# A change to a kernel

A Trainium2 kernel in Tile. Each change is traced through the code before it is run; then its result is given, and at the end why.

## The inputs

From the reference program:

~~~python
D_MODEL = 1024
BATCH = 1
SEQ = 256
DEPTH = 2
CHUNK = 64
Q_BLOCK = 128
HEAD_DIM = 64
MEM_LEN = 256
MEM_HEADS = 4
MEM_W = MEM_HEADS * HEAD_DIM
MIX_W = D_MODEL
BR_W = MIX_W - MEM_W
A_HEADS = BR_W // HEAD_DIM
B_HEADS = BR_W // (2 * HEAD_DIM)
LORA_W = 64
LORA_A = 64
N_A = DEPTH // 2
N_B = DEPTH - N_A
A_SHIFT = 3 * BR_W + LORA_W + LORA_A
A_IN = A_SHIFT + BR_W + 2 * MEM_W
B_IN = 2 * BR_W + 2 * MEM_W
NORM_EPS = 1e-6
LNX_EPS = 64e-5
DEPTH_2 = 1
N_META = 16
D_FF = 2816
RET_HEADS = 4
RET_DK = 256
RET_DV = 512
RET_CHUNK = 128
ATT_HEADS = 8
ATT_DH = 128
IDX_HEADS = 8
IDX_DH = 64
TOPK_MAX = 256
DSA_QBLOCK = 32
ROPE_THETA = 10000.0
EPS = 1e-6
RET_QK = RET_HEADS * RET_DK
RET_V = RET_HEADS * RET_DV
ATT_W = ATT_HEADS * ATT_DH
IDX_Q = IDX_HEADS * IDX_DH
IN_SPLITS = (RET_QK, RET_QK, RET_V, RET_V, ATT_W, ATT_W, ATT_W, IDX_Q, IDX_DH, IDX_HEADS, D_MODEL, D_MODEL)
D_IN = sum(IN_SPLITS)
_drawn_inputs = setup_inputs
def setup_inputs(seed=0):
    out = dict(first_inputs(seed))
    for name, value in second_inputs(seed + 1).items():
        if name != "x":
            out[name + "_2"] = value
    return out
def setup_inputs(seed=0):
    import zlib
    import numpy as np
    out = dict(_drawn_inputs(seed))
    spreads = {}
    factors = {'mem_norm': 7.294,
     'b_lam_q1': 2.758,
     'b_lam_k1': 4.443,
     'ffn1_norm_2': 8.0,
     'mix_norm_2': 5.692,
     'ffn2_norm_2': 21.468,
     'final_norm_2': 8.295}
    for name, (base, spread) in spreads.items():
        noise = np.random.default_rng([zlib.crc32(name.encode()), seed]).standard_normal(out[name].shape)
        drawn = base * np.exp(spread * noise) if base else spread * noise
        out[name] = __import__('jax').numpy.asarray(drawn.astype(out[name].dtype))
    for name, factor in factors.items():
        out[name] = (out[name] * factor).astype(out[name].dtype)
    return out
~~~

## The kernel

This version passes the check below. Parts that the changes do not touch are left out, as marked.

~~~python
import math
from contextlib import ExitStack, nullcontext
from itertools import islice
import numpy as np
import concourse.bass as bass
import concourse.tile as tile
from concourse import mybir
F32 = mybir.dt.float32
F32R = mybir.dt.float32r
I32 = mybir.dt.int32
AF = mybir.ActivationFunctionType
ALU = mybir.AluOpType
AX = mybir.AxisListType
PSUM = bass.MemoryType.PSUM
D = 1024
S = 256
NM = 16
T = S + NM
KT = 8
BIG = 1.0e37
KAPPA = 0.5 * math.exp(-0.5)
LAM_INIT = 0.8 - 0.6 * math.exp(-0.3)
EPS = 1e-6
LNX_EPS = 64e-5
ADD, MUL, SUB, MAX, MIN = ALU.add, ALU.mult, ALU.subtract, ALU.max, ALU.min
PV_SPEC = [
# ... lines 27 to 30 left out
PV = {}
# ... lines 32 to 35 left out
NPV = _o
RS = (0.2740662447456736, -1.1455030286913832, 1.3682845506009778, -1.824370273953474, 3.6487528783626475)
ENG = lambda nc: (nc.vector, nc.gpsimd)
ST = None
HI = (1000, 1000)
WN = [10, 0, 0, 0, 0]
PRE, PRE2 = (6,), ((7, "c"),)
MID = 4
KV3 = (0, 6, 1)
HP = (4, 2)
PX = ()
CAT = [0, 1, 2, 3, 6, 7, 4, 5]
def alibi_slopes(n):
    def pow2(m):
        start = 2.0 ** (-8.0 / m)
        return [start ** (i + 1) for i in range(m)]
    c = 2 ** int(math.floor(math.log2(n)))
    s = pow2(n) if c == n else pow2(c) + pow2(2 * c)[0::2][: n - c]
    return np.array(s, dtype=np.float32)
# ... lines 55 to 87 left out
    at = np.arange(T, dtype=f)
    def rope(d):
        inv = (f(10000.0) ** (-np.arange(0, d, 2, dtype=f) / f(d))).astype(f)
        ang = (at[None, :] * inv[:, None]).astype(f)
        return np.cos(ang).astype(f), np.sin(ang).astype(f)
# ... lines 93 to 102 left out
        def dm(k0, nk, q0, nq):
            k = (k0 + np.arange(nk))[:, None]
            q = (q0 + np.arange(nq))[None, :]
            df = q - k
            return np.where(df >= 0, np.exp(np.float64(log_g[h]) * np.maximum(df, 0)), 0.0).astype(f)
# ... lines 108 to 116 left out
CONST_SHAPES = {k: v.shape for k, v in make_consts().items()}
def both(*streams):
    live = [[g, total, 0.0] for g, total in streams]
    while live:
        s = min(live, key=lambda s: s[2] / s[1])
        try:
            c = next(s[0])
        except StopIteration:
            live.remove(s)
            continue
        s[2] += c
        yield c
def chain(*gens):
    for g in gens:
        yield from g
def weave(*streams):
    for _ in both(*streams):
        pass
class Net:
    def __init__(self, ctx, tc, a, out, taps=None):
# ... lines 137 to 139 left out
        pool = lambda name, bufs=1, **k: ctx.enter_context(tc.tile_pool(name=name, bufs=bufs, **k))
        self.cp = pool("consts")
        self.sp = pool("small", 4)
        self.tp = pool("temps", 2)
        self.hp = pool("acts")
        self.rp = pool("resid")
        self.pm = pool("psmm", 3, space=PSUM)
        self.n = 0
        self.tabs = {}
        self.early, self.hold = [], None
        self.pv = self.cp.tile([128, NPV], F32, name="pv")
        nc.scalar.dma_start(self.pv, a["pv"])
        self.ident = self.const("ident")
        self.ones = self.cp.tile([128, 128], F32, name="ones")
        nc.vector.memset(self.ones, 1.0)
        self.pick = self.cp.tile([128, 11], F32, name="pick")
        nc.gpsimd.memset(self.pick, 0.0)
        nc.gpsimd.memset(self.pick[:, 5:6], 1.0)
    def nm(self, s):
        self.n += 1
        return f"{s}_{self.n}"
    def const(self, name, pool=None, dt=F32):
        t = (pool or self.cp).tile([128, CONST_SHAPES[name][1]], dt, name="c_" + name, tag="c_" + name)
        self.nc.scalar.dma_start(t, self.a["c_" + name])
        return t
    def tap(self, name, ap):
        if name in self.taps:
            self.nc.sync.dma_start(self.taps[name], ap)
    def ps(self, name="ps", tag="g"):
        tag = tag if tag in self.banks else "g"
        return self.pg.tile([128, 512], F32, name=self.nm(name), tag=tag, bufs=self.banks[tag])
    def g(self, name, k):
        return self.pv[:, PV[name] + k: PV[name] + k + 1]
    def first(self, gen, offset=1000):
        while True:
            with self.tc.high_priority(offset=offset):
                try:
                    c = next(gen)
                except StopIteration:
                    return
            yield c
    def wraw(self, src, kn, m):
        raw = self.wps[0].tile([128, 8, 128], F32, name=self.nm("wraw"), tag="wraw", bufs=4)
        self.nc.sync.dma_start(raw[:, :kn, :m], src)
        return raw
    def wload(self, src, kn, m):
        nc = self.nc
        if self.early:
            return self.early.pop()
        raw = self.wraw(src, kn, m)
        i = self.nw % len(self.wps)
        self.nw += 1
        hi = self.wps[i].tile([128, 8, 128], F32R, name=self.nm("whi"), tag=f"whi{i}")
        lo = self.wps[i].tile([128, 8, 128], F32R, name=self.nm("wlo"), tag=f"wlo{i}")
        nc.scalar.copy(hi[:, :kn, :m], raw[:, :kn, :m])
        hold = self.hold[1] if self.hold and self.nw > self.hold[0] else None
        with self.tc.issue_after(hold) if hold else nullcontext():
            nc.vector.tensor_sub(lo[:, :kn, :m], raw[:, :kn, :m], hi[:, :kn, :m].bitcast(F32))
        return hi, lo
    def proj(self, w, j, x, c0=0, c1=S, m=128, ks=None, tag=None):
        nc = self.nc
        src = self.a[w]
        first, last = ks or (0, src.shape[2])
        K = last - first
        ps = self.ps("pmm", tag) if tag else self.pm.tile([128, 512], F32, name=self.nm("pmm"), tag="mm")
        o = ps[:m, 0:c1 - c0]
        n = -(-K // 8)
        base, ext = divmod(K, n)
        k0, done = first, 0
        for i in range(n):
            kn = base + (1 if i < ext else 0)
            hi, lo = self.wload(src[j, :, k0:k0 + kn, :], kn, m)
            for k in range(kn):
                xh, xl = x[k0 + k]
                nc.tensor.matmul(o, hi[:, k, :m], xh[:, c0:c1], start=(done == 0), stop=False)
                nc.tensor.matmul(o, hi[:, k, :m], xl[:, c0:c1], start=False, stop=False)
                done += 1
                nc.tensor.matmul(o, lo[:, k, :m], xh[:, c0:c1], start=False, stop=(done == K))
            k0 += kn
        return o
    def split(self, pool, x, n, tag, scale=None, lotag=None):
        nc = self.nc
        hi = pool.tile([128, n], F32R, name=self.nm(tag + "h"), tag=tag + "h", bufs=1)
        lo = pool.tile([128, n], F32R, name=self.nm(tag + "l"), tag=lotag or tag + "l", bufs=1)
        if scale is None:
            nc.scalar.copy(hi, x)
            nc.vector.tensor_sub(lo, x, hi[:].bitcast(F32))
        else:
            nc.scalar.activation(hi, x, AF.Copy, scale=scale)
            nc.vector.scalar_tensor_tensor(lo, x, scale, hi[:].bitcast(F32), MUL, SUB)
        return hi, lo
    def mm(self, out, lhsT, rhs, start=True, stop=True):
        return self.nc.tensor.matmul(out, lhsT, rhs, start=start, stop=stop)
    def warm(self, n, after=None, tag="g"):
        if n:
            ps = self.ps("warm", tag)
            with self.tc.issue_after(after.ins) if after else nullcontext():
                for _ in range(n):
                    self.mm(ps[:, 0:128], self.ones, self.ones)
    def rsqrt(self, x, shape, tag):
        nc = self.nc
        p, n = shape
        mk = lambda s, dt=F32: self.sp.tile([128, n], dt, name=self.nm(tag + s), tag=f"rsq{s}{n}")[:p]
# ... lines 243 to 259 left out
    def toks(self, n):
        return [(i, t0, min(128, n - t0)) for i, t0 in enumerate(range(0, n, 128))]
    def sums(self, acc, k, x, n, last=KT - 1, tag=None, eng=None):
        nc = self.nc
        if tag is None and k == 0:
            sq = self.tp.tile([128, T], F32, name=self.nm("acc"), tag="acc", bufs=1)[:, :n]
        else:
            sq = self.tp.tile([128, T], F32, name=self.nm("sq"), tag="sq")[:, :n]
# ... lines 268 to 279 left out
    def rms(self, acc, n, d=D, tag="rn"):
# ... lines 281 to 288 left out
        xs = self.sp.tile([128, len(tt)], F32, name=self.nm("xs"), tag="xs%d" % len(tt))
# ... lines 290 to 294 left out
    def spread(self, rs, n, hold=None):
        nc = self.nc
        dg = self.tp.tile([128, T], F32, name=self.nm("dg"), tag="dg", bufs=1)
        ps = self.ps()
        for i, t0, tn in self.toks(n):
            r = nc.vector.tensor_scalar(dg[:tn, t0:t0 + tn], self.ident[:tn, :tn], rs[:tn, i:i + 1], None, MUL)
            if hold is not None:
                self.hold = (self.nw + hold, r.ins)
            self.mm(ps[:, t0:t0 + tn], self.ones[:tn, :], dg[:tn, t0:t0 + tn])
        return ps[:, :n]
    def row(self, rs, n, tag, pool=None, hold=None):
        t = (pool or self.hp).tile([128, T], F32, name=self.nm(tag), tag=tag)[:, :n]
        self.nc.scalar.copy(t, self.spread(rs, n, hold))
        return t
    def gained(self, pool, k, x, g, n, tag, at=None):
        nc = self.nc
        if at:
            hi, lo = at(k)
        else:
            hi = pool.tile([128, n], F32R, name=self.nm(tag + "h"), tag=f"{tag}{k}h", bufs=1)
            lo = pool.tile([128, n], F32R, name=self.nm(tag + "l"), tag=f"{tag}{k}l", bufs=1)
        nc.scalar.activation(hi, x, AF.Copy, scale=g)
        nc.vector.scalar_tensor_tensor(lo, x, g, hi[:, :].bitcast(F32), MUL, SUB)
        return hi, lo
    def next_norm(self, gname, g0, n, tag=None):
        r = self.h = dict(parts=[], acc=[], n=n)
        def after(k, sums=True):
            x = self.xt[k][:, T - n:T]
            r["parts"].append(self.gained(self.hp, k, x, self.g(gname, g0 + k), n, "h"))
            if sums:
                self.sums(r["acc"], k, x, n, tag=tag)
        self.after = after
    def normed(self, hold=None):
        n = self.h["n"]
        with self.tc.high_priority(offset=HI[0]):
            rs = self.rms(self.h["acc"], n)
            return self.h["parts"], rs, self.row(rs, n, "hrow", hold=hold)
    def transpose(self, out, in_):
        p = in_.shape[0]
        b = in_.base_partition() if hasattr(in_, "base_partition") else 0
        self.nc.tensor.transpose(out, in_, self.ident[b:b + p, b:b + p])
    def gate(self, pool, ps, row, tag, bufs=1):
        nc = self.nc
        n = ps.shape[1]
        x = self.tp.tile([128, S], F32, name=self.nm("gx"), tag="gx")[:, :n]
        nc.vector.tensor_mul(x, ps, row)
        th = self.tp.tile([128, S], F32, name=self.nm("th"), tag="th")[:, :n]
        nc.scalar.activation(th, x, AF.Tanh, scale=0.5)
        sg = pool.tile([128, n], F32, name=self.nm(tag), tag=tag, bufs=bufs)
        nc.vector.scalar_tensor_tensor(sg, th, 1.0, x, ADD, MUL)
        return sg
    def mem_load(self, mp, k, what):
        t = mp.tile([128, S], F32, name=self.nm("mem"), tag="mem", bufs=3)
        self.nc.sync.dma_start(t, self.a["memT"][:, k, :])
        return t
    def mem_kv(self, l, pool, mp, kv, tag=None, at=None):
        nc = self.nc
        mk, xs = [], []
# ... lines 353 to 364 left out
        for j in range(2):
            ps = self.proj(f"w_mem_kv{l}", j, mk, tag=tag)
            t = pool.tile([128, S], F32, name=self.nm("mkF"), tag=f"mkF{l}{j}")
# ... lines 368 to 370 left out
        vT = kv["v"] = [pool.tile([128, 256], F32, name=self.nm("mvT"), tag=f"mvT{l}{i}") for i in range(2)]
        for j in range(2):
            ps = self.proj(f"w_mem_kv{l}", 2 + j, mk, tag=tag)
            t = self.tp.tile([128, S], F32, name=self.nm("mvF"), tag="gx")
# ... lines 375 to 382 left out
    def mem_attn(self, q, kv, gate, pool, res, tmp, tag="mcat"):
        nc = self.nc
        kF, vT = kv["k"], kv["v"]
        for j in range(2):
            es = {}
            for half in range(2):
                t0 = 128 * half
                mx = self.sp.tile([128, 2], F32, name=self.nm("mx"), tag="mx")
                sm = self.sp.tile([128, 2], F32, name=self.nm("sm"), tag="smx")
                pss = [self.ps("pms", "a"), self.ps("pms", "a")]
                for e in range(2):
                    pr = slice(64 * e, 64 * e + 64)
                    self.mm(pss[e][:, 0:256], q[j][pr, t0:t0 + 128], kF[j][pr, :])
                    nc.vector.tensor_reduce(mx[:, e:e + 1], pss[e][:, 0:256], AX.X, MAX)
                nc.vector.tensor_scalar(mx, mx, -0.125, None, MUL)
                for e in range(2):
                    ex = es[half, e] = tmp(8 * j + 2 * half + e)
                    nc.scalar.activation(ex, pss[e][:, 0:256], AF.Exp, bias=mx[:, e:e + 1], scale=0.125,
                                         accum_out=sm[:, e:e + 1])
                nc.vector.reciprocal(sm, sm)
                for e in range(2):
                    nc.vector.tensor_scalar(es[half, e], es[half, e], sm[:, e:e + 1], None, MUL)
                yield 0.9
            pTs = []
            for e in range(2):
                pt = self.ps("pmt", "b")
                for i in range(2):
                    for half in range(2):
                        self.transpose(pt[:, 256 * i + 128 * half:256 * i + 128 * half + 128],
                                       es[half, e][:, 128 * i:128 * i + 128])
                for i in range(2):
                    pT = tmp(8 * j + 4 + 2 * e + i)
                    (nc.vector.tensor_copy if i else nc.scalar.copy)(pT, pt[:, 256 * i:256 * i + 256])
                    pTs.append(pT)
                yield 0.9
            po = self.ps("pmo", "b")
            for e in range(2):
                h = 2 * j + e
                for i in range(2):
                    self.mm(po[64 * e:64 * e + 64, 0:256], vT[i][:, 64 * h:64 * h + 64], pTs[2 * e + i], i == 0, i == 1)
            y = self.tp.tile([128, S], F32, name=self.nm("ym"), tag="th")
            nc.vector.tensor_mul(y, po[:, 0:256], gate[j])
            res[6 + j] = self.split(pool, y, S, f"{tag}{6 + j}", scale=0.5)
            yield 1.8
    def out_start(self, l, cat, ks, nj):
        ys = self.ys = []
        for j in range(nj):
            y = self.hp.tile([128, S], F32, name=self.nm("yo"), tag=f"h{j}l")
            self.nc.scalar.copy(y, self.proj(f"w_out{l}", j, [cat[k] for k in CAT[:ks]], ks=(0, ks)))
            ys.append(y)
            yield 0.32 * ks
    def out_proj(self, l, cat, ks, mid=()):
# ... lines 435 to 437 left out
        for j in range(KT):
# ... lines 439 to 441 left out
            else:
                ys.append(self.hp.tile([128, S], F32, name=self.nm("yo"), tag=f"h{j}l"))
# ... lines 444 to 449 left out
        for k in range(KT):
            t = self.tp.tile([128, S], F32, name=self.nm("pn"), tag="pn", bufs=2)
            nc.vector.scalar_tensor_tensor(t, ys[k], self.g("post_norm", 8 * l + k), b, MUL, MUL)
            (nc.vector if k in PX else nc.gpsimd).tensor_add(self.xr[k], t, self.xr[k])
            self.after(k)
    def pool(self, es, name, side="left", space=None):
        kw = dict(space=space) if space else dict(side=side)
        return es.enter_context(self.tc.tile_pool(name=name, bufs=1, reuse_waits="tile", **kw))
    def layer0(self, kvs):
        nc = self.nc
        with ExitStack() as es:
            lp = self.pool(es, "l0")
            mk = self.maker(lp)
            core, prep, memp = ExitStack(), ExitStack(), ExitStack()
# ... lines 464 to 470 left out
            gate, qm, gm, cat = {}, [], [], {}
            def gates(js):
                for j in js:
                    gate[j] = self.gate(lp, self.proj("a_w_in", 19 + j, hn), row, f"gate{j}")
                    yield 2.6
            def memq():
                for j in range(2):
                    t = mk(f"qm{j}", [128, S])
                    nc.vector.tensor_mul(t, self.proj("a_w_in", 25 + j, hn), row)
                    qm.append(t)
                    yield 2.6
                for j in range(2):
                    gm.append(self.gate(lp, self.proj("a_w_in", 27 + j, hn), row, f"gm{j}"))
                    yield 2.6
            def join(g):
                for j in (2 * g, 2 * g + 1):
                    pt = self.ps("pyt")
                    for hf in range(2):
                        self.transpose(pt[:, 128 * hf:128 * hf + 128],
                                       catf[g][:, hf, 2 * (j % 2):2 * (j % 2) + 2, :].rearrange("p a b -> p (a b)"))
                    y = self.tp.tile([128, S], F32, name=self.nm("yb"), tag="pn")
                    nc.vector.scalar_tensor_tensor(y, pt[:, 0:S], self.g("lnx_w", j), bsum[j], MUL, ADD)
                    nc.vector.scalar_tensor_tensor(y, y, self.g("lnx_b", j), gate[j], ADD, MUL)
                    hi = mk(f"bv{j}", [128, S], F32R)
                    lo = mk(f"gate{j}", [128, S], F32R)
                    nc.scalar.activation(hi, y, AF.Copy, scale=0.5)
                    nc.vector.scalar_tensor_tensor(lo, y, 0.5, hi[:].bitcast(F32), MUL, SUB)
                    cat[j] = (hi, lo)
                    yield 0.5
            R = [{"Y": catf[g]} for g in range(3)]
            prep_ = lambda g: self._rwkv_prep(st, g, bsum, R[g])
            sub = lambda g: self._rwkv_sub(st, g, R[g])
            keys = lambda g, h: self._rwkv_keys(st, g, h, R[g])
            pre = lambda g, h: self._rwkv_pre(st, g, h, R[g])
            solve = lambda g, h: self.first(self._rwkv_solve(st, g, h, R[g]))
            norm = lambda g: self._rwkv_norm(st, R[g])
            kp = lambda g, h: chain(keys(g, h), pre(g, h))
            ksp = lambda g: chain(keys(g, 0), sub(g), pre(g, 0))
            weave((prep_(0), 24))
            weave((chain(keys(0, 0), sub(0)), 10), (prep_(1), 24))
            weave((chain(pre(0, 0), both((solve(0, 0), 6), (kp(0, 1), 8)), solve(0, 1), norm(0)), 24), (sub(1), 6),
                  (prep_(2), 24))
            prep.close()
# ... lines 514 to 517 left out
            def at(k):
                if k < 2:
                    t = p1.tile([128, 2, S], F32R, name=self.nm("m"), tag=f"ar{k}", bufs=3)
                    return t[:, 0, :], t[:, 1, :]
                if k < 6:
                    return [p1.tile([128, S], F32R, name=self.nm("m"), tag=old[2 * k - 4 + i], bufs=3) for i in range(2)]
                return [mp.tile([128, S], F32R, name=self.nm("m"), tag=f"m{2 * k + i}") for i in range(2)]
            kv0 = self.mem_kv(0, kvp, mp, self.kv[0], at=at)
            attn = self.mem_attn(qm, self.kv[0], gm, mp, cat, lambda n: p1.tile(
                [128, S], F32, name=self.nm("mtmp"), tag=old[n % 8], bufs=3))
            weave((chain(keys(1, 0), pre(1, 0), both((solve(1, 0), 6), (kp(1, 1), 8))), 24), (sub(2), 6),
                  (chain(gates((0, 1, 2)), join(0), gates((3, 4, 5))), 18))
            weave((chain(solve(1, 1), norm(1)), 7), (chain(keys(2, 0), pre(2, 0)), 14),
                  (chain(memq(), kv0), 24))
            weave((chain(both((solve(2, 0), 6), (kp(2, 1), 8)), join(1)), 14), (attn, 12))
            weave((self.first(chain(solve(2, 1), norm(2), join(2))), 8), (attn, 10))
            weave((self.out_start(0, cat, 4, 8), 20))
            core.close()
            self.wps = self.wps + [self.pool(es, "weights1")]
            kv1 = self.mem_kv(1, kvp, self.pool(es, "memp1"), self.kv[1], "c")
            for _ in range(KT):
                next(kv1)
# ... lines 540 to 543 left out
            self.hk = self.normed(0)
            weave((kv1, 10))
            memp.close()
    def maker(self, pool):
        return lambda tag, shape, dt=F32, bufs=1: pool.tile(shape, dt, name=self.nm(tag), tag=tag, bufs=bufs)
    def psc(self, name="psc"):
        return self.ps(name, "c")
    def _rwkv_setup(self, mk, mk2, hn):
        nc = self.nc
        p2c = dict(ind2=2, ind2T=128, bones=128)
        c = {}
        for n, w in p2c.items():
# ... lines 556 to 564 left out
        MKT = []
        for h in range(8):
            t = mk(f"MK{h}", [128, 512])
            nc.gpsimd.memset(t, 0.0)
            MKT.append(t)
        S1 = mk("S1", [128, 2, 128])
        nc.gpsimd.memset(S1, 0.0)
        st = dict(c=c, half_pv=half_pv, MKT=MKT, nmk=0, S1=S1, hn=hn, mk=mk, mk2=mk2)
        ps = self.proj("a_w_in", 18, hn)
        st["ps"] = {j: self.proj("a_w_in", j, hn, tag="c") for j in PRE}
# ... lines 575 to 584 left out
        st.update(wdad=wdad, tw=tw)
        return st
    def _shifted(self, st, jt, dst, ps=None):
        nc, mk = self.nc, st["mk2"]
        if ps is None:
            ps = st["ps"].pop(jt, None) or self.proj("a_w_in", jt, st["hn"])
        z = mk("shz", [128, S + 1], bufs=2)
        nc.gpsimd.memset(z[:, 0:1], 0.0)
        nc.vector.tensor_mul(z[:, 1:S + 1], ps, st["row"])
        d = mk("shd", [128, S])
        nc.gpsimd.tensor_sub(d, z[:, 0:S], z[:, 1:S + 1])
        nc.vector.scalar_tensor_tensor(dst, d, self.g("mu", jt), z[:, 1:S + 1], MUL, ADD)
    def _rwkv_prep(self, st, g, bsum, R=None):
        nc = self.nc
        mk, mk2 = st["mk"], st["mk2"]
        c, half_pv = st["c"], st["half_pv"]
        v3 = lambda t: t[:].rearrange("p (h t) -> p h t", h=2)
        fx = mk("fx", [128, 4], bufs=3)
        vT = [mk(f"vT{i}", [128, 256], bufs=3) for i in range(2)]
        btT, ktT = mk("btT", [128, 256], bufs=3), mk("ktT", [128, 256], bufs=3)
        AR = [mk(f"ar{jj}", [128, 2, 2, 128], bufs=3) for jj in range(2)]
        bt = [mk(f"bt{jj}", [128, 2, 128], bufs=3) for jj in range(2)]
        kt = [mk(f"kt{jj}", [128, 2, 128], bufs=3) for jj in range(2)]
        R.update(AR=AR, bt=bt, kt=kt, vT=vT, btT=btT, ktT=ktT, fx=fx)
# ... lines 609 to 611 left out
        nc.scalar.dma_start(w2a2[64:128, :], self.a["a_a2"][:, gs])
        kF, ta, lx, li, kp = ([mk2(f"{n}{jj}", sh) for jj in range(2)] for n, sh in (
            ("kF", [128, S]), ("ta", [128, S]), ("lx", [128, 2, 130]), ("li", [128, 2, 128]), ("kp", [128, S])))
        pst = self.ps("pkn")
        for jj in range(2):
            j = 2 * g + jj
            self._shifted(st, 6 + j, kF[jj])
            sq = self.tp.tile([128, T], F32, name=self.nm("sq"), tag="sq")[:, :S]
# ... lines 620 to 623 left out
        xs = self.sp.tile([128, 8], F32, name=self.nm("xk"), tag="xk", bufs=2)
        nc.vector.tensor_scalar(xs, pst[:, 0:8], 1e-12, None, MAX)
        rk = self.rsqrt(xs[:], (128, 8), "rk")
        for jj in range(2):
# ... lines 628 to 631 left out
            th = self.tp.tile([128, S], F32, name=self.nm("thw"), tag="th")
            nc.scalar.activation(th, ps[:, 0:S], AF.Tanh, bias=half_pv[:, j:j + 1], scale=0.5)
            cs = mk2("cs", [128, 2, 130])
            nc.gpsimd.memset(cs[:, :, 0:1], 0.0)
            for half in range(2):
                nc.vector.tensor_tensor_scan(cs[:, half, 1:129], th[:, 128 * half:128 * half + 128],
                                             self.ones, 0.0, ADD, ADD)
            bm = self.sp.tile([128, 2, 2], F32, name=self.nm("bm"), tag="bm")
            nc.gpsimd.tensor_scalar(bm[:, :, 0:1], cs[:, :, 64:65], KAPPA, None, MUL)
            nc.gpsimd.tensor_scalar(bm[:, :, 1:2], cs[:, :, 64:65], -KAPPA, None, MUL)
            for half in range(2):
                nc.scalar.activation(lx[jj][:, half, 0:129], cs[:, half, 0:129], AF.Exp,
                                     bias=bm[:, half, 0:1], scale=-KAPPA)
                nc.scalar.activation(li[jj][:, half, :], cs[:, half, 1:129], AF.Exp,
                                     bias=bm[:, half, 1:2], scale=KAPPA)
            nc.gpsimd.tensor_sub(fx[:, jj:jj + 1], cs[:, 0, 128:129], cs[:, 0, 64:65])
            nc.gpsimd.tensor_add(fx[:, jj:jj + 1], fx[:, jj:jj + 1], cs[:, 1, 64:65])
            nc.scalar.activation(fx[:, jj:jj + 1], fx[:, jj:jj + 1], AF.Exp, scale=-KAPPA)
            ps2 = self.ps("pla")
# ... lines 651 to 653 left out
        for jj in range(2):
# ... lines 655 to 669 left out
            nc.vector.tensor_scalar(t1, ta[jj], half_pv[:, 12 + j:13 + j], half_pv[:, 18 + j:19 + j], MUL, ADD)
            nc.gpsimd.tensor_mul(kp[jj], t1, kF[jj])
            nc.vector.tensor_mul(kt[jj], v3(kp[jj]), li[jj])
            yield 1.0
        for jj in range(2):
# ... lines 675 to 678 left out
            bs = mk2("ka", [128, S])
            nc.gpsimd.tensor_mul(bs, rF, kp[jj])
            bj = mk2("bj", [128, 128])
            nc.scalar.activation(bj, c["bones"], AF.Copy, scale=self.g("r_k", j))
# ... lines 683 to 687 left out
            self._shifted(st, 12 + j, v)
            nc.gpsimd.tensor_mul(bsum[j], bsum[j], v)
            pt = self.ps("pvt")
            for i in range(2):
# ... lines 692 to 698 left out
    def _rwkv_sub(self, st, g, R):
        nc = self.nc
        mk, c = st["mk"], st["c"]
        AR, bt = R["AR"], R["bt"]
        pcs = [self.psc("pdg0"), self.psc("pdg1")]
        for e in range(2):
            pr = slice(64 * e, 64 * e + 64)
            for half in range(2):
                for jj in range(2):
                    a = half * 2 + jj
                    for q in range(4):
                        tq = slice(32 * q, 32 * q + 32)
                        self.mm(pcs[e][tq, 32 * a:32 * a + 32], AR[jj][pr, half, 0, tq], bt[jj][pr, half, tq])
        cm = mk("ysq", [128, 8, 64])[:].rearrange("p a b -> p (a b)")[:, 0:256].rearrange("p (a s) -> p a s", a=8)
        for e in range(2):
            nc.vector.tensor_mul(cm.rearrange("p (a e) s -> p e a s", e=2)[:, e],
                                 pcs[e][:, 0:128].rearrange("p (a s) -> p a s", a=4),
                                 c["m32"][:, None, :].to_broadcast([128, 4, 32]))
        yield 3.0
        cd = mk("X", [128, 16, 32])
        nc.gpsimd.memset(cd, 0.0)
        nc.vector.tensor_add(cd[:, :, 0:8].rearrange("p s h -> p h s"), cm[:, :, 0:16], cm[:, :, 16:32])
        ct = mk("ct", [128, 512])
        nc.vector.transpose(ct, cd[:].rearrange("p a b -> p (a b)"))
        ctv = ct[:].rearrange("p (a b c) -> p a b c", a=16, b=2)
        X = mk("X", [128, 16, 2, 16])
        Xf = X[:].rearrange("p a b c -> p (a b c)")
        nc.gpsimd.memset(Xf, 0.0)
        for b in range(2):
            nc.gpsimd.memset(Xf[:, 16 * b:16 * b + 33 * 15 + 1:33], 1.0)
        for i in range(15):
            n = 15 - i
            tm = mk("tm", [128, 128])[:, 0:n * 2 * (i + 1)].rearrange("p (i b s) -> p i b s", i=n, b=2)
            av = ctv[:, i, :, i + 1:16].rearrange("p b i -> p i b")[:, :, :, None].to_broadcast([128, n, 2, i + 1])
            xv = X[:, i:i + 1, :, 0:i + 1].to_broadcast([128, n, 2, i + 1])
            nc.vector.tensor_mul(tm, av, xv)
            nc.vector.tensor_add(X[:, i + 1:16, :, 0:i + 1], X[:, i + 1:16, :, 0:i + 1], tm)
            if i % 5 == 4:
                yield 1.5
        xt = mk("xt", [128, 512], bufs=2)
        nc.vector.transpose(xt, Xf)
        R["xt"] = xt[:].rearrange("p (t h) -> p t h", t=16)
        yield 0.5
    def _rwkv_keys(self, st, g, half, R):
        nc, c = self.nc, st["c"]
        AR, bt, kt = R["AR"], R["bt"], R["kt"]
        MK = R["MK", half] = []
        for i in range(4):
            jj, pr = i // 2, slice(64 * (i % 2), 64 * (i % 2) + 64)
            ps = self.psc("pA")
            self.mm(ps[:, 0:128], AR[jj][pr, half, 0, :], bt[jj][pr, half, :])
            self.mm(ps[:, 128:256], bt[jj][pr, half, :], AR[jj][pr, half, 1, :])
            self.mm(ps[:, 256:512], kt[jj][pr, half, :], AR[jj][pr, half, :, :])
            m = st["MKT"][st["nmk"] % 8]
            st["nmk"] += 1
            nc.vector.copy_predicated(m, c["maskA"], ps)
            MK.append(m)
            yield 0.9
    def _rwkv_pre(self, st, g, half, R):
        nc, mk, c = self.nc, st["mk"], st["c"]
        h_ = lambda t, i: t[:, 128 * i:128 * i + 128]
        MK = R["MK", half]
        DT = mk("DT", [128, 4, 8, 16], bufs=2)
        nc.vector.tensor_mul(DT, R["xt"][:, :, 4 * half:4 * half + 4].rearrange("p t h -> p h t")[:, :, None, :]
                             .to_broadcast([128, 4, 8, 16]),
                             c["blk"][:, None, :, None].to_broadcast([128, 4, 8, 16]))
        dt = [DT[:, i, :, :].rearrange("p a b -> p (a b)") for i in range(4)]
        def four(tag, f, bufs):
            ps = self.psc("pL")
            for i in range(4):
                self.mm(h_(ps, i), *f(i))
            t = mk(tag, [128, 512], bufs=bufs)
            nc.scalar.copy(t, ps)
            return [h_(t, i) for i in range(4)]
        l = four("Ln", lambda i: (dt[i], MK[i][:, 0:128]), 2)
        yield 0.9
        lt = four("Lt", lambda i: (MK[i][:, 0:128], dt[i]), 2)
        yield 0.9
        l2 = four("Ln", lambda i: (lt[i], l[i]), 2)
        yield 0.9
        lt2 = four("LLt", lambda i: (l[i], lt[i]), 2)
        yield 0.9
        lt4 = four("LLLL", lambda i: (l2[i], lt2[i]), 2)
        yield 0.9
        R["F", half] = (dt, lt4, lt2, lt)
    def psw(self, name):
        return self.ps(name, "w")
    def _rwkv_solve(self, st, g, half, R):
        nc, mk, S1 = self.nc, st["mk"], st["S1"]
        o_ = lambda ps, i: ps[:, 64 * i:64 * i + 64]
        AR, btT, ktT, fx, Y = R["AR"], R["btT"], R["ktT"], R["fx"], R["Y"]
        MK, vt = R["MK", half], R["vT"][half]
        ps = self.psw("pX")
        for i in range(4):
            if half and i % 2 == 0:
                self.mm(ps[:, 64 * i:64 * i + 128], AR[i // 2][:, half, 0, :], S1[:, i // 2, :], True, False)
            self.mm(o_(ps, i), MK[i][:, 256:384], o_(vt, i), half == 0, half == 0 or i % 2 == 1)
        W = mk("W1", [128, 256])
        nc.scalar.copy(W, ps[:, 0:256])
        yield 0.9
        for s in range(4):
            ps = self.psw("pW")
            for i in range(4):
                self.mm(o_(ps, i), R["F", half][s][i], o_(W, i))
            W2 = mk(f"W{s % 2}", [128, 256])
            if s == 0:
                nc.scalar.copy(W2, ps[:, 0:256])
            else:
                nc.vector.tensor_add(W2, W, ps[:, 0:256])
            W = W2
            yield 0.7
        if half == 0:
            ps = self.psw("pS")
            for i in range(4):
                p0 = 64 * (i % 2)
                o = ps[p0:p0 + 64, 64 * (i // 2):64 * (i // 2) + 64]
                self.mm(o, o_(btT, i), o_(W, i), True, False)
                self.mm(o, o_(ktT, i), o_(vt, i), False, True)
            for e in range(2):
                pr = slice(64 * e, 64 * e + 64)
                nc.vector.tensor_mul(S1[pr, :, pr], ps[pr, 0:128].rearrange("p (j v) -> p j v", j=2),
                                     fx[pr, 0:2, None].to_broadcast([64, 2, 64]))
        ps = self.psw("pY")
        for i in range(4):
            if half and i % 2 == 0:
                self.mm(ps[:, 64 * i:64 * i + 128], AR[i // 2][:, half, 1, :], S1[:, i // 2, :], True, False)
            self.mm(o_(ps, i), MK[i][:, 128:256], o_(W, i), half == 0, False)
            self.mm(o_(ps, i), MK[i][:, 384:512], o_(vt, i), False, half == 0 or i % 2 == 1)
        nc.scalar.copy(Y[:, half].rearrange("p a b -> p (a b)"), ps[:, 0:256])
        yield 1.5
    def _rwkv_norm(self, st, R):
        nc, mk, Y = self.nc, st["mk"], R["Y"]
        Yh = Y[:].rearrange("p a b c -> p (a b) c")
        mean = self.sp.tile([128, 8], F32, name=self.nm("mean"), tag="mean", bufs=2)
        nc.vector.tensor_reduce(mean, Yh, AX.X, ADD)
        nc.vector.tensor_scalar(mean, mean, -1.0 / 64, None, MUL)
        nc.vector.tensor_add(Yh, Yh, mean[:, :, None].to_broadcast([128, 8, 64]))
        ysq = mk("ysq", [128, 8, 64])
        nc.scalar.activation(ysq, Yh, AF.Square)
        var = self.sp.tile([128, 8], F32, name=self.nm("var"), tag="var", bufs=2)
        nc.vector.tensor_reduce(var, ysq, AX.X, ADD)
        nc.vector.tensor_scalar(var, var, 1.0 / 64, LNX_EPS, MUL, ADD)
        rs = self.rsqrt(var[:], (128, 8), "rv")
        nc.vector.tensor_mul(Yh, Yh, rs[:, :, None].to_broadcast([128, 8, 64]))
        yield 0.1
    def layer1(self):
        with ExitStack() as es:
            cat = self._layer1(self.pool(es, "l1"))
            self.next_norm("ffn1", 0, T)
            self.out_proj(1, cat, 6)
    def _layer1(self, lp):
        nc = self.nc
        mk = self.maker(lp)
# ... lines 852 to 855 left out
        def parts(ks):
            for k in ks:
                hn.append(self.gained(lp, k, self.xr[k], self.g("pre_norm", 8 + k), S, "m"))
        pr = self.sp.tile([128, 4], F32, name=self.nm("lam"), tag="lam", bufs=1)
# ... lines 860 to 863 left out
        nlam = self.sp.tile([128, 4], F32, name=self.nm("nlam"), tag="nlam", bufs=1)
# ... lines 865 to 869 left out
        O = [mk(f"bO{i}", [128, 6, 128]) for i in range(2)]
        osq = self.sp.tile([128, 12], F32, name=self.nm("osq"), tag="osq", bufs=1)
        def kvp(j):
            return self.kvps[j] if j in self.kvps else self.proj("w_kv", j, hk)
# ... lines 874 to 887 left out
        def query(j):
            t = mk(f"bq{j}", [128, S])
            nc.vector.tensor_mul(t, self.proj("b_w_in", j, hn), row)
            qF.append(t)
            yield 2.6
        def attend(h):
            at = []
            pss = [self.ps("pbs", "a") for c in range(2)]
            for half in range(2):
                nk = 128 * (half + 1)
                bias = alibi[:, 384 * h + 128 * half:384 * h + 128 * half + nk]
                nmx = self.sp.tile([128, 2], F32, name=self.nm("nmx"), tag="nmx")
                sm = self.sp.tile([128, 2], F32, name=self.nm("smb"), tag="smb")
# ... lines 901 to 932 left out
        def heads(hs):
            for h in hs:
                if h < 5:
                    yield from query(h + 1)
                if h < 4:
                    yield from kv(h + 2)
                yield from self.first(attend(h))
                if h in (2, 4, 5):
                    with self.tc.high_priority(offset=1000):
                        scales(*{2: (0, 3), 4: (3, 5), 5: (5, 6)}[h])
        def scales(h0, h1):
            n = 2 * (h1 - h0)
            xs = self.sp.tile([128, n], F32, name=self.nm("xo"), tag=f"xo{n}", bufs=1)
            nc.vector.tensor_scalar(xs, osq[:, 2 * h0:2 * h1], 1.0 / 128, EPS, MUL, ADD)
            r = self.rsqrt(xs[:], (128, n), "ro")
            nc.vector.tensor_scalar(r, r, 0.5 * (1.0 - LAM_INIT), None, MUL)
            for h in range(h0, h1):
                ro[h] = r[:, 2 * (h - h0):2 * (h - h0) + 2]
        def join(j):
            pt = self.ps("pby", "b")
            for half in range(2):
                o = mk("on", [128, 128], bufs=2)
                nc.vector.tensor_scalar(o, O[half][:, j, :], ro[j][:, half:half + 1], None, MUL)
                self.transpose(pt[:, 128 * half:128 * half + 128], o)
            y = mk("yb", [128, S], bufs=2)
            nc.vector.scalar_tensor_tensor(y, pt[:, 0:S], self.g("subln", 0), gate[j], MUL, MUL)
            cat[j] = self.split(lp, y, S, f"bcat{j}")
            yield 0.5
        def gates(js):
            for j in js:
                gate[j] = self.gate(lp, self.proj("b_w_in", 6 + j, hn), row, f"bgate{j}")
                yield 2.6
        def memq():
            for j in range(2):
                t = mk(f"bqm{j}", [128, S])
                nc.vector.tensor_mul(t, self.proj("b_w_in", 12 + j, hn), row)
                qm.append(t)
                yield 2.6
            for j in range(2):
                gm.append(self.gate(lp, self.proj("b_w_in", 14 + j, hn), row, f"bgm{j}"))
                yield 2.6
# ... lines 974 to 977 left out
        weave((heads(range(6)), 57),
              (chain(memq(), self.first(self.mem_attn(qm, self.kv[1], gm, lp, cat, lambda n: lp.tile(
# ... lines 980 to 985 left out
    def ffn(self, n, c0, wg, wu, wd, nxt):
# ... lines 987 to 989 left out
        with self.tc.tile_pool(name=self.nm("ffn"), bufs=1, reuse_waits="tile") as fp:
# ... lines 991 to 1014 left out
    def rope_pair(self, p1, p2, cols, rt, o1, o2):
        nc = self.nc
        n = p1.shape[1]
        c, s = rt[:, cols], rt[:, T + cols.start:T + cols.stop]
        t = [self.mt.tile([128, T], F32, name=self.nm("rt"), tag=f"rt{i}", bufs=2)[:, :n] for i in range(2)]
        nc.vector.tensor_mul(t[0], p1, c)
        nc.vector.tensor_mul(t[1], p2, s)
        nc.vector.tensor_sub(o1, t[0], t[1])
        t = [self.mt.tile([128, T], F32, name=self.nm("rt"), tag=f"rt{i}", bufs=2)[:, :n] for i in range(2)]
        nc.vector.tensor_mul(t[0], p2, c)
        nc.vector.tensor_mul(t[1], p1, s)
        nc.vector.tensor_add(o2, t[0], t[1])
    def rope_in(self, ps, cols, rt, base, hd, out):
# ... lines 1028 to 1031 left out
        t = self.mt.tile([128, T], F32, name=self.nm("rt"), tag="rt0", bufs=2)[:, :n]
        u = self.mt.tile([128, T], F32, name=self.nm("rt"), tag="rt1", bufs=2)[:, :n]
# ... lines 1034 to 1039 left out
    def mixer(self):
        with ExitStack() as es:
            pool = lambda name: es.enter_context(self.tc.tile_pool(name=name, bufs=1, reuse_waits="tile"))
            self._mixer(pool)
    def _mixer(self, pool):
# ... lines 1045 to 1047 left out
        mk = self.maker(mp)
        rt, dec, adm = (self.tabs[j] for j in (5, 8, 11))
        hn, rs, row = self.normed(3)
        def tables(ii):
            for i in ii:
                nc.vector.tensor_mul(rt[:, T * i:T * i + T], rt[:, T * i:T * i + T], row)
# ... lines 1054 to 1056 left out
        W = dict(rq=0, rk=8, rv=16, rg=32, aq=48, ak=56, av=64, iq=72, gr=76, ga=84)
        def pj(nm, j, cols):
            return self.proj("w_in", W[nm] + j, hn, cols.start, cols.stop)
        yr = []
        KQ = ((0, 128, 16, 0, 256), (128, 128, 128, 256, 144), (256, 16, 256, 400, 16))
        with self.tc.tile_pool(name="ret", bufs=1, reuse_waits="tile") as rp:
# ... lines 1063 to 1082 left out
            def ret_mix(h, kF, qF, vT):
                sT = []
                for i, (k0, kn, q0, d0, nq) in enumerate(KQ):
                    ps = self.ps("prs")
                    for e in range(2):
                        self.mm(ps[:kn, 0:nq], kF[e][:, k0:k0 + kn], qF[e][:, q0 - NM:q0 - NM + nq], e == 0, e == 1)
                    t = mr(f"sT{i}", [kn, nq], bufs=2)
                    nc.vector.scalar_tensor_tensor(t, ps[:kn, 0:nq], 1.0 / 16, dec[:kn, 416 * h + d0:416 * h + d0 + nq],
                                                   MUL, MUL)
                    sT.append(t)
                acc, ys = [], []
                for vj in range(4):
                    ps = self.ps("pry")
                    for i, (k0, kn, q0, d0, nq) in enumerate(KQ):
                        self.mm(ps[:, q0 - NM:q0 - NM + nq], vT[i][:, 128 * vj:128 * vj + 128], sT[i], i == 0, i == 2)
                    y = mr(f"ry{vj}", [128, S], bufs=2)
# ... lines 1099 to 1105 left out
            def ret_gate(h, ys):
                for vj in range(4):
                    j = 4 * h + vj
                    sg = self.gate(mp, pj("rg", j, real), rrow, "rsg", bufs=2)
                    t = mr("ryg", [128, S], bufs=2)
                    nc.vector.tensor_mul(t, ys[vj], sg)
                    yr.append(self.split(mp, t, S, f"yr{j}", scale=0.5))
# ... lines 1113 to 1139 left out
        for half in range(2):
# ... lines 1141 to 1154 left out
            for r in range(8):
                m8 = self.sp.tile([128, 8], F32, name=self.nm("m8"), tag="m8")
# ... lines 1157 to 1164 left out
        AK = ((0, 16), (16, 128), (144, 128))
# ... lines 1166 to 1182 left out
        def attend(h, akF, aqF):
            es_ = []
            for half in range(2):
# ... lines 1186 to 1188 left out
                nmx = self.sp.tile([128, 1], F32, name=self.nm("nmx"), tag="anm")
                sm = self.sp.tile([128, 1], F32, name=self.nm("asm"), tag="asm")
# ... lines 1191 to 1214 left out
        def sig(nme, j):
            x = self.tp.tile([128, S], F32, name=self.nm("gx"), tag="gx")
            nc.vector.tensor_mul(x, pj(nme, j, real), rrow)
            t = self.tp.tile([128, S], F32, name=self.nm("gt"), tag="th")
            nc.scalar.activation(t, x, AF.Tanh, scale=0.5)
            return t
        def ret_out(j):
            t = mk(f"m{j}", [128, S])
            g = sig("gr", j)
            nc.vector.scalar_tensor_tensor(t, g, 1.0, self.proj("w_ret", j, yr), ADD, MUL)
            m1.append(t)
# ... lines 1226 to 1241 left out
    def final_norm(self):
# ... lines 1243 to 1245 left out
        self.fo = [fp.tile([128, D], F32, name=f"fo{i}") for i in range(2)]
        def after(k):
            t = fp.tile([128, S], F32, name=f"fx{k}", tag="fx", bufs=2)
            nc.scalar.activation(t, self.xr[k], AF.Copy, scale=self.g("final", k))
            self.sums(self.facc, k, self.xr[k], S)
            ps = self.ps("pf")
            for half in range(2):
                self.transpose(ps[:, 128 * half:128 * half + 128], t[:, 128 * half:128 * half + 128])
            for half in range(2):
                (nc.vector.tensor_copy if half else nc.scalar.copy)(
                    self.fo[half][:, 128 * k:128 * k + 128], ps[:, 128 * half:128 * half + 128])
        self.after = after
    def finish(self):
        nc = self.nc
        rs = self.rms(self.facc, S)
        for half in range(2):
            for c in range(2):
                o = self.fo[half][:, 512 * c:512 * c + 512]
                if c:
                    nc.scalar.activation(o, o, AF.Copy, scale=rs[:, half:half + 1])
                else:
                    nc.vector.tensor_scalar(o, o, rs[:, half:half + 1], None, MUL)
                (nc.scalar if c else nc.sync).dma_start(
                    self.out[0, 128 * half:128 * half + 128, 512 * c:512 * c + 512], o)
    def run(self, upto=99):
# ... lines 1271 to 1273 left out
        warm = self.sp.tile([128, 1], F32, name="warm", bufs=1)
# ... lines 1275 to 1277 left out
        for k in range(0, KT, 2):
            t = self.rp.tile([128, 2, T], F32, name=f"x{k}", tag=f"x{k}")
            self.xt += [t[:, i, :] for i in range(2)]
            nc.sync.dma_start(t, self.a["xT"][:, k:k + 2, :])
        self.xr = [t[:, NM:T] for t in self.xt]
        self.next_norm("pre_norm", 0, S)
        for k in range(KT):
            self.after(k, False)
        with ExitStack() as es:
            self.pg, self.banks = self.pool(es, "ps0", space=PSUM), dict(g=2, c=2, w=1)
            self.warm(WN[0], tag="w")
            self.layer0(kvs)
        self.wps = self.wps[:2] + [self.pool(self.ctx, "weights2")]
        if upto >= 1:
            with ExitStack() as es:
                self.pg, self.banks = self.pool(es, "ps1", space=PSUM), dict(g=1, a=2, b=2)
                self.layer1()
        kvs.close()
        self.pg, self.banks = self.pool(self.ctx, "ps2", space=PSUM), dict(g=5)
        tabs = ExitStack()
        self.tabp = self.pool(tabs, "tabs", "right")
# ... lines 1299 to 1309 left out
def pack_w(w, m=128):
    K, M = w.shape
    return np.ascontiguousarray(w.reshape(K // 128, 128, M // m, m).transpose(2, 1, 0, 3))
def pack_f(v):
    return np.asarray(v, np.float32).reshape(-1, 128).T
# ... lines 1315 to 1350 left out
def body(tc, a, out, taps=None, upto=99):
    with ExitStack() as ctx:
        Net(ctx, tc, a, out, taps).run(upto)
def kernel(**inputs):
# ... lines 1355 to 1360 left out
    for name, v in layout(inputs).items():
        arrays[f"in_{name}"] = v
        args[name] = nc.dram_tensor(f"in_{name}", v.shape, _mybir.dt.from_np(v.dtype), kind="ExternalInput").ap()
    out = nc.dram_tensor("out_0", (1, S, D), F32, kind="ExternalOutput").ap()
# ... lines 1365 to 1369 left out
~~~

## The check

Each version is built for the chip and then run in the instruction-level simulator with its race detector on. The run must end, and the outputs must be finite and agree with the reference within bounds. A version can fail by a data race, a semaphore race, a deadlock, NaN or inf, wrong values, a read of memory that it has not written, or a refusal by the build. The simulator fills memory that was never written with NaN and refuses most reads of bytes that still belong to an earlier tile. Tile gives a tile its slot at its first write; tiles of one tag take their slots in the order in which the code first writes them, while other ready work may be reordered; a deadlock over slots is found when the kernel is built.

## Change 1, to the kernel above

~~~diff
--- before.py
+++ after.py
@@ -502,7 +502,7 @@
             sub = lambda g: self._rwkv_sub(st, g, R[g])
             keys = lambda g, h: self._rwkv_keys(st, g, h, R[g])
             pre = lambda g, h: self._rwkv_pre(st, g, h, R[g])
-            solve = lambda g, h: self.first(self._rwkv_solve(st, g, h, R[g]))
+            solve = lambda g, h: self._rwkv_solve(st, g, h, R[g])
             norm = lambda g: self._rwkv_norm(st, R[g])
             kp = lambda g, h: chain(keys(g, h), pre(g, h))
             ksp = lambda g: chain(keys(g, 0), sub(g), pre(g, 0))
@@ -1284,7 +1284,7 @@
         for k in range(KT):
             self.after(k, False)
         with ExitStack() as es:
-            self.pg, self.banks = self.pool(es, "ps0", space=PSUM), dict(g=2, c=2, w=1)
+            self.pg, self.banks = self.pool(es, "ps0", space=PSUM), dict(g=1, c=2, w=2)
             self.warm(WN[0], tag="w")
             self.layer0(kvs)
         self.wps = self.wps[:2] + [self.pool(self.ctx, "weights2")]
~~~

### Trace

1. Hunk 1 (`layer0`): `solve` becomes the bare generator `_rwkv_solve`, without `self.first`. Code order and yields stay; only scheduling priority changes. It touches tag `w` PSUM tiles and `W0`, `W1`, `S1`, `Y`. Hunk 2 (`run`): in pool `ps0`, tag `g` goes from 2 bufs to 1 and tag `w` from 1 to 2; `c` stays 2.

2. Does PSUM still fit? `self.pm = pool("psmm", 3, space=PSUM)` holds tag `mm` with 3 slots of [128, 512] F32, 2 KiB each, so one bank each. `ps0` held 2+2+1 = 5 and now holds 1+2+2 = 5. The total is 8 banks both times, and 8 is what the Trainium skill's PSUM page gives per partition. It fits.

3. Does the bare generator work where it is used? `both((solve(0, 0), 6), (kp(0, 1), 8))` calls `next(s[0])` and adds the yielded cost; `_rwkv_solve` yields 0.9, four times 0.7, then 1.5, and `first` passed exactly those on. `chain(solve(1, 1), norm(1))` uses `yield from`. The creation order of the tiles is unchanged. Closed by `yield c` in `first`.

4. Do two slots for `w` open a hazard in the solve? Trip half=0: `pX` is written, then copied to `W`; s=0..3 each write a `pW` and read it out once; `pS` is read by the two `tensor_mul` into `S1`; `pY` is read by the copy to `Y`. Each tile has one bank and its readers need no later `w` tile. The half=1 trip is the same without `pS`. Accumulation stays inside one tile, as before. More slots only relax waits. The warm-up, `self.warm(WN[0], tag="w")`, takes one slot. No fault.

5. Who draws from `g` in `ps0`? `ps` reads `tag = tag if tag in self.banks else "g"`. The dict has keys g, c, w. So `"a"` and `"b"` both fall to `g` during `layer0`. The printed callers there are `spread`, `_rwkv_prep` (`pkn`, `pla`, `pvt`), `join` (`pyt`), and `mem_attn` (`pms`, `pmt`, `pmo`).

6. Does any of these keep two `g` tiles live at once? `join`: one `pt` per j, read once by the `scalar_tensor_tensor` that makes `y`. It needs one slot. `_rwkv_prep`: `pst` is read by `tensor_scalar(xs, pst[:, 0:8], ...)`. The lines that write it, and the `ps` read by `th`, are partly left out, so nothing is concluded there. `spread`: one tile, copied out by `row` where `row` calls it.

7. `mem_attn`, first trip j=0, half=0: `pss = [self.ps("pms", "a"), self.ps("pms", "a")]` makes P0 and P1, both tag `g`, with `bufs=self.banks[tag]` = 1. In order:
   - e=0: the matmul writes P0, which takes the only slot; `tensor_reduce` reads P0 into `mx[:, 0:1]`.
   - e=1: the matmul's first write to P1 needs a `g` slot, so P0 must be released.
   - `tensor_reduce(mx[:, 1:2], P1)` follows that matmul.
   - `nc.vector.tensor_scalar(mx, mx, -0.125, None, MUL)` reads both columns, so it needs the reduction of P1.
   - `activation(ex, pss[0][:, 0:256], AF.Exp, bias=mx[:, 0:1], ...)` reads P0 again, with the scaled `mx` as bias.

8. Can P0 be released before that exp? A release depends on all accessors of the tile, and the exp of e=0 is one. The cycle is: write of P1 -> release of P0 -> exp on P0 -> scaled `mx` -> reduction of P1 -> write of P1. Could reordering break it? Every edge is a data dependence or the single slot; no priority or other ready work removes one. Writing P1 first would only swap roles: P1's exp then needs the reduction of P0. With `g=2` P0 and P1 had a slot each and the cycle did not exist.

9. Is this code really run with the `ps0` banks? `attn = self.mem_attn(qm, self.kv[0], gm, mp, cat, ...)` is consumed in `layer0` by `weave(..., (attn, 12))` and `weave(..., (attn, 10))`, inside the `with` that sets `dict(g=1, c=2, w=2)`. The generator body, and so `self.ps`, runs then. The next bank dict, with `a=2, b=2`, is assigned only after `self.layer0(kvs)` returns. Some `layer0` lines are left out, but the printed lines show no other assignment of `self.banks` before `layer1`.

10. Remaining `mem_attn` tiles: each `pmt` is copied out before the next, and `pmo` is read by one `tensor_mul`. These would live with one slot.

11. Weighing: hunk 1 is harmless, the bank total is legal, and `w=2` is safe. The certain fault is the slot cycle over `g` in `mem_attn` of layer 0, met while the kernel is being built, before any value exists. The forecast is a deadlock.

Verdict before the run: it deadlocks (chance of passing: 2 in 100).

### Result

The version deadlocked.

~~~text
DeadlockException: Deadlock detected!
Tile whi_831_3301 (needed by I-3303, InstTensorCopy from kernel.py::194) is waiting for a slot of tag 'whi1' of pool 'weights' (bufs=1); all of that tag's slots are held by whi_821_3259.
Tile whi_836_3322 (needed by I-3324, InstTensorCopy from kernel.py::194) is waiting for a slot of tag 'whi0' of pool 'weights' (bufs=1); all of that tag's slots are held by whi_826_3280.
Tile wraw_850_3383 (needed by I-3384, InstDMACopy from kernel.py::183) is waiting for a slot of tag 'wraw' of pool 'weights' (bufs=4); all of that tag's slots are held by wraw_830_3299, wraw_835_3320, wraw_840_3341, wraw_845_3362.
Tile pms_717_2916 (needed by I-2919, InstMatmult from kernel.py::232) is waiting for a slot of tag 'g' of pool 'ps0' (bufs=1); all of that tag's slots are held by pms_716_2915.
If the tiles on a line above must be live at the same time, raise bufs= for their tag or give some of them another tag.
  line 1365, in kernel: with _tile.TileContext(nc, schedule_with_timeline_sim=True) as tc:
~~~

## Trying a fix

Steps 7 and 8 found this: `pms_717` waits for the one `g` slot of `ps0`, held by `pms_716`; the `weights` lines are likely backlog. Layer 0's pair needs two slots. Tag `w` now has two; layer 1 must keep `a`, since `w` would fall to its single `g`.

~~~diff
--- before.py
+++ after.py
@@ -390,5 +390,5 @@
                 mx = self.sp.tile([128, 2], F32, name=self.nm("mx"), tag="mx")
                 sm = self.sp.tile([128, 2], F32, name=self.nm("sm"), tag="smx")
-                pss = [self.ps("pms", "a"), self.ps("pms", "a")]
+                pss = [self.ps("pms", "a" if "a" in self.banks else "w") for _ in range(2)]
                 for e in range(2):
                     pr = slice(64 * e, 64 * e + 64)
~~~

In layer 0 both score tiles get a `w` slot, and both are read for the last time before the generator yields. `_rwkv_solve` also holds no `w` tile over a yield, so code order always finds slots. The total stays at 8 banks, and layer 1 is unchanged. The risk is a later left-out user of `g` in layer 0, such as `mem_kv` or `out_proj`, that keeps two tiles live; the printed users need one, so a pass is likely. Chance of passing: 88 in 100.

The patched version passed the check.

The pass confirms that the pair of score tiles was the only cycle in the way, and that one `g` slot serves the rest of layer 0 in the check; the patched version was not run on a chip. The patch cures the fault and keeps both hunks. In layer 0 each pair fills both `w` slots, so the pairs and the tiles of `_rwkv_solve` wait for each other's slots. Tag `c` also has two slots there; that choice was not run.

## Why change 1 failed

A tile cannot be written until its tag has a free slot, and a slot is not free while a reader of its holder is pending. The build's message shows the second `pms` tile waiting for the single `g` slot of `dict(g=1, c=2, w=2)`, which the first holds. Before the change, `g=2` gave each tile of the pair a slot, so the write of the second did not wait for the release of the first.

On a chip. The build stops while the instructions are being ordered, so no program exists and nothing reaches a chip.

The trace in hindsight. Steps 7 and 8 decided it, with step 5 supplying the fallback to `g` and step 9 showing that layer 0 runs it. Recounted: 3+2+2+1 banks before the change and 3+1+2+2 after it, 8 both times; the patch leaves that count alone. Step 6 left `_rwkv_prep` open because lines are left out. The patched version passed with `g=1`, so one slot sufficed there, and for `pmt` and `pmo` as step 10 held. Step 4 found `w=2` safe for the solve alone; the patched version also draws the score tiles from `w`, and it passed. The trace did not foresee the `whi` and `wraw` waits. They are gone in the patched version, which changes no weight load, so they were likely backlog of the one cycle. No second fault showed.

To carry over. When the slots of a PSUM tag are cut, list every caller that falls back to that tag under the bank dict then in force, and count the tiles that must be live together, above all where a later read of one tile needs a value computed from the next.
